# A change to a kernel

A Trainium2 kernel in Tile. Each change is traced through the code before it is run; then its result is given, and at the end why.

## The inputs

From the reference program:

~~~python
D_MODEL = 1024
BATCH = 1
SEQ = 512
DEPTH = 2
GRID_W = 64
CTX_LEN = 256
Q_BLOCK = 128
EPS = 1e-6
ROPE_BASE = 10000.0
H_A = 8
Q_LORA = 384
KV_LORA = 256
NOPE_A = 64
ROPE_A = 32
V_A = 64
H_B = 4
DH_B = 64
V_B = 2 * DH_B
D_FF = 2816
CONV_W = 3
QKV_B = H_B * 2 * DH_B
IN_W = Q_LORA + KV_LORA + ROPE_A + 3 * QKV_B + 2 * D_MODEL
N_EVEN = (DEPTH + 1) // 2
N_ODD = DEPTH // 2
POOL_WINDOWS = (2, 4, 8, 16)
POOL_GROUPS = 4
POOL_WIDTH = D_MODEL // 2
POOL_GDIM = POOL_WIDTH // POOL_GROUPS
SGU_GROUPS = 4
SGU_WIDTH = D_MODEL // 2
SGU_GDIM = SGU_WIDTH // SGU_GROUPS
SGU_CHUNK = 128
EVEN_IN = POOL_WIDTH + 2 * SGU_WIDTH
EVEN_MIX = POOL_WIDTH + SGU_WIDTH
NSA_HEADS = 8
NSA_KV_GROUPS = 2
NSA_HPG = NSA_HEADS // NSA_KV_GROUPS
NSA_HEAD_DIM = 64
NSA_WIDTH = NSA_HEADS * NSA_HEAD_DIM
NSA_KV_WIDTH = NSA_KV_GROUPS * NSA_HEAD_DIM
CMP_BLOCK = 32
CMP_STRIDE = 16
CMP_HIDDEN = 128
SEL_BLOCK = 64
SEL_TOPK = 16
WINDOW = 512
FORCE_SCORE = 1.0e4
ROPE_THETA = 500000.0
def setup_inputs(seed=0):
    out = dict(first_inputs(seed))
    for name, value in second_inputs(seed + 1).items():
        if name != "x":
            out[name + "_2"] = value
    return out
def setup_inputs(seed=0):
    import zlib
    import numpy as np
    out = dict(_drawn_inputs(seed))
    spreads = {}
    factors = {'g_mix': 8.0,
     'g_ffn': 3.745,
     'g_q': 8.0,
     'g_kv': 8.0,
     'lam_q1': 7.201,
     'lam_k1': 8.0,
     'lam_q2': 6.692,
     'lam_k2': 7.873,
     'g_sub': 8.0,
     'conv_b': 8.0,
     'ev_sgu_ln_b_2': 6.504,
     'od_cmp_k_pos_2': 8.0}
    for name, (base, spread) in spreads.items():
        noise = np.random.default_rng([zlib.crc32(name.encode()), seed]).standard_normal(out[name].shape)
        drawn = base * np.exp(spread * noise) if base else spread * noise
        out[name] = __import__('jax').numpy.asarray(drawn.astype(out[name].dtype))
    for name, factor in factors.items():
        out[name] = (out[name] * factor).astype(out[name].dtype)
    return out
~~~

## The kernel

This version passes the check below. Parts that the changes do not touch are left out, as marked.

~~~python
import contextlib
import itertools
import math
import numpy as np
import concourse.bass as bass
import concourse.tile as tile
from concourse import mybir
F32 = mybir.dt.float32
F32R = mybir.dt.float32r
I32 = mybir.dt.int32
BF16 = mybir.dt.bfloat16
AF = mybir.ActivationFunctionType
ALU = mybir.AluOpType
AX = mybir.AxisListType
PSUM = bass.MemoryType.PSUM
DRAM = bass.MemoryType.DRAM
D = 1024
KD = 8
T = 512
TC = 256
TJ = T + TC
L = 2
H_A, H_B = 8, 4
NFF = 22
# ... lines 25 to 27 left out
BLOCKS = [(0, 2), (2, 4), (6, 4), (10, 4), (14, 4), (18, 4)]
COLS = {}
# ... lines 30 to 63 left out
    for k0, nk in BLOCKS:
        step = 8 // nk
        for m0 in range(0, KD, step):
# ... lines 67 to 82 left out
    w_in, w_quk, w_va, w_br, w_out, w_up, w_down = [], [], [], [], [], [], []
# ... lines 84 to 113 left out
        w_br.append(np.stack([np.concatenate([ba[m], bb[m]], axis=1) for m in range(KD)]))
        w_out.append(np.stack(_mtiles(g["w_out"][l])))
        up = _mtiles(g["w_up"][l])
# ... lines 117 to 159 left out
    rows = np.concatenate([np.arange(h * 64, h * 64 + 64) for j in range(4) for h in (j, 4 + j)]
                          + [np.arange(512, 1024)])
# ... lines 162 to 194 left out
    rows, colsp = (t // 64).astype(np.float32), (t % 64).astype(np.float32)
# ... lines 196 to 202 left out
    ra = np.ones((128, TJ), np.float32)
# ... lines 204 to 228 left out
class Build:
    def __init__(self, nc, tc, io, stop=None):
        self.nc, self.tc, self.io, self.stop = nc, tc, io, stop
    def col(self, name, j=0, n=1):
        c0, _ = COLS[name]
# ... lines 234 to 236 left out
    def weights(self, ap, n=1024, spare=False, pool=False, raw=None):
        nc = self.nc
        if raw is None:
            raw = self.wp.tile([128, 1024], F32, name="wraw", tag="raw", bufs=self.nw[0])
            nc.sync.dma_start(raw[:, :n], ap)
        if spare and self.joint:
            hi, lo = (self.p6.tile([128, 2 * TJ], F32R, name="wspare", tag="u6", bufs=self.n6) for _ in range(2))
        elif spare:
            hi, lo = (self.p4.tile([128, 2 * T], F32R, name="wspare", tag="u4", bufs=self.n4) for _ in range(2))
        else:
            hi = self.wp.tile([128, 1024], F32R, name="whi", tag="whi", bufs=self.nw[1])
            lo = self.wp.tile([128, 1024], F32R, name="wlo", tag="wlo", bufs=self.nw[1])
        with self.ahead_by(self.W["pri"][self.phase]):
            nc.scalar.activation(hi[:, :n], raw[:, :n], AF.Copy)
            (nc.gpsimd if pool else nc.vector).tensor_sub(lo[:, :n], raw[:, :n], hi[:, :n].bitcast(F32))
        return hi, lo
    def ahead_by(self, n):
        return self.tc.high_priority(offset=n) if n else contextlib.nullcontext()
    def split(self, dst, src, rows=slice(0, 128), c=slice(None), scale=None, srows=None):
        nc = self.nc
        hi, lo = dst[rows, 0, c], dst[rows, 1, c]
        if scale is None:
            nc.scalar.activation(hi, src, AF.Copy)
            nc.vector.tensor_sub(lo, src, hi.bitcast(F32))
        else:
            nc.scalar.activation(hi, src, AF.Copy, scale=scale) if isinstance(scale, float) else \
                nc.scalar.activation(hi, src, AF.Identity, scale=scale)
            nc.vector.scalar_tensor_tensor(lo, src, scale, hi.bitcast(F32), op0=ALU.mult, op1=ALU.subtract)
    def mm(self, out, w, x, wcols, xcols, first, last, wrows=slice(0, 128), xrows=slice(0, 128)):
# ... lines 266 to 272 left out
    def rsqrt(self, sums, n, scale, eps, r=None):
# ... lines 274 to 292 left out
    def t3(self):
        return self.p3.tile([128, TJ], F32, name="t3", tag="t3", bufs=self.n3)
# ... lines 295 to 298 left out
    def psJ(self):
        return self.pp.tile([128, 1024], F32, name="psJ", tag="J", bufs=self.banks[0])
    def psM(self):
        return self.pp.tile([128, 512], F32, name="psM", tag="M", bufs=self.banks[1])
    @contextlib.contextmanager
    def psum(self, *banks):
        with self.tc.tile_pool(name="pp", bufs=1, space=PSUM) as pp:
            self.pp, self.banks = pp, banks
            yield
    def tt(self):
        return self.t3() if self.joint else self.t2()
    def uu(self):
        return self.u6() if self.joint else self.u4()
# ... lines 312 to 318 left out
    def out(self, n, apart=False):
        if n <= T:
            return [(self.bank(), 0, n)]
        if apart:
            return [(self.psM(), 0, T), (self.psM()[:, :n - T], T, n)]
        j = self.psJ()
        return [(j[:, :T], 0, T), (j[:, T:n], T, n)]
    def prods(self, units, K, cs, ks=range(KD), first=True, last=True):
        for i, k in enumerate(ks):
            x = self.parts(K[k])
            for pieces, w, w0 in units:
                wc = slice(w0 + k * 128, w0 + k * 128 + 128)
                for a, b in ((0, 0), (0, 1), (1, 0)):
                    for c in cs:
                        for ps, c0, c1 in pieces:
                            lo, hi = max(c.start, c0), min(c.stop, c1)
                            if lo < hi:
                                self.nc.tensor.matmul(ps[:, lo - c0:hi - c0], w[a][:, wc], x[b][:, lo:hi],
                                                      start=first and i == 0 and a == b,
                                                      stop=last and i == len(ks) - 1 and a == 1)
            yield
    @staticmethod
    def run_all(g):
        for _ in g:
            pass
    def beside(self, main, side):
        for _ in main:
# ... lines 346 to 348 left out
        ahead, self.ahead = self.ahead, []
        return [(pieces, ahead[i] if i < len(ahead) else self.weights(ap), 0) for i, (ap, pieces) in enumerate(zip(src, banks))]
    def banks5(self):
        js = [self.psJ() for _ in range(2)]
        return [[(js[i // 2][:, i % 2 * T:i % 2 * T + T], 0, T)] for i in range(4)] + [[(self.psM(), 0, T)]]
    def start(self, units, K, segs):
        tail, self.tail = self.tail, iter(())
        self.beside(itertools.chain(*(self.prods(units, K, [c]) for c in segs)), tail)
    def finish(self, units, K, ks, segs, take, chain, pace, nxt=(), end=None):
        nxt = iter(nxt)
# ... lines 359 to 370 left out
        self.tail = itertools.chain(chain(segs[1]), end() if end else ())
# ... lines 372 to 374 left out
    def square(self, st, x, c, last, scale=1.0):
# ... lines 376 to 382 left out
        first = c.start not in st["n"]
# ... lines 384 to 389 left out
        ps = self.psM()
# ... lines 391 to 397 left out
        row = self.psM()
# ... lines 399 to 408 left out
    def ada_block(self, l, j, cnd, raw, pool=False):
# ... lines 410 to 417 left out
    def step(self, n=1):
        for _ in range(n):
            if self.side is not None and next(self.side, self) is self:
                self.side = None
# ... lines 422 to 443 left out
        ps = self.psM()
# ... lines 445 to 449 left out
    def lin(self, ps, w, H, n, nk=KD, w0=0, wm=128, rows=128):
# ... lines 451 to 459 left out
    def gates(self, l, H, n, pre, out, apart=0):
# ... lines 461 to 465 left out
        def part(i, j, pieces, get):
            t = self.t3()
            def done(c0, c1, ps):
                nc.scalar.activation(t[:, c0:c1], ps, AF.Tanh, scale=0.5)
                if len(out) == j:
                    out.append(self.dp.tile([128, TJ], F32, name="gate", tag="gate", bufs=2 * KD))
                if c1 == pieces[-1][1]:
                    nc.scalar.dma_start(out[j][:, pieces[0][0]:c1], t[:, pieces[0][0]:c1])
            if get is not None:
                done(0, T, get)
                yield
            else:
                fetch(i + 1)
                yield from self.project(w.pop(i), H, n, done, pieces=pieces)
# ... lines 480 to 484 left out
        for i, (j, pieces) in enumerate(jobs):
# ... lines 486 to 488 left out
        V = [self.p6.tile([128, 6, heads, 2, 128 // heads], F32R, name="V", tag="u6", bufs=self.n6) for _ in range(4)]
        p = self.psJ()
        outs = [self.psM() for _ in range(4)] + [p[:, :512], p[:, 512:]]
# ... lines 492 to 507 left out
    def project(self, w, H, n, done, nk=KD, w0=0, pieces=((0, T), (T, TJ))):
        for c0, c1 in pieces:
            if c0 >= n:
                continue
            ps = self.psM()
            for k in range(nk):
                wc = slice(w0 + k * 128, w0 + k * 128 + 128)
                self.mm(ps[:, :c1 - c0], w, self.parts(H[k]), wc, slice(c0, c1), k == 0, k == nk - 1)
                yield
            done(c0, c1, ps[:, :c1 - c0])
    def spill(self, t, n):
        d = self.dp.tile([128, TJ], F32, name="heads", tag="heads", bufs=8)
        self.nc.gpsimd.dma_start(d[:, :n], t[:, :n])
        return d
# ... lines 522 to 536 left out
        ps = self.psM()
# ... lines 538 to 570 left out
        for half, r in ((0, lo), (1, up)):
# ... lines 572 to 578 left out
        for half, r, o in ((0, lo, up), (1, up, lo)):
# ... lines 580 to 589 left out
    def b_scores(self, l, h, nq):
        nc = self.nc
        b = self.b[h]
        scale = 64 ** -0.5
        L1 = b["l1"] = self.small()
        b["P"] = []
        wait = []
# ... lines 597 to 603 left out
        for t in range(4):
            c = self.small()
            P = [self.t3() for _ in range(2)]
            for i in range(2):
# ... lines 608 to 612 left out
                if i == 0 and wait:
                    join(*wait.pop())
                yield
            wait.append((t, c, P))
            b["P"].append(P[0])
        if nq > T:
            Pc = [self.t3() for _ in range(2)]
            for t in range(2):
# ... lines 621 to 629 left out
                join(*wait.pop())
                wait.append((4 + t, c, P))
                yield
            b["Pc"] = Pc[0]
        join(*wait.pop())
# ... lines 635 to 638 left out
        ob, sq = self.t3(), self.t3()
# ... lines 640 to 655 left out
        b.update(ob=ob, sq=sq)
# ... lines 657 to 659 left out
        ob, sq = b["ob"], b["sq"]
        ntt = nq // 128
        ps = self.psM()
# ... lines 663 to 680 left out
    def a_inputs(self, l, H, nq):
        nc = self.nc
        raw, acc2 = [], self.t3()
# ... lines 684 to 703 left out
        ps = self.psM()
        self.colsum(ps, acc2, 6)
        r = self.rsqrt(ps[:, :6], 6, 1.0 / 256, EPS)
        cq, acc = [], self.t3()
        yield from self.a_cq(l, 0, H, nq, cq, acc)
        row = self.psJ()
        self.rowcast(row, r, 6)
        ckv = []
# ... lines 712 to 723 left out
        ps = self.psM()
# ... lines 725 to 730 left out
    def a_cq(self, l, m, H, nq, cq, acc):
        nc = self.nc
        w = self.weights(self.io["w_in"][l, 28 + m])
        u, s = self.u6(), acc if m == 0 else self.t3()
        def done(c0, c1, ps):
            self.split(u, ps, c=slice(c0, c1), scale=self.col(f"g_q{l}", m))
# ... lines 737 to 739 left out
        yield from self.project(w, H, nq, done)
        cq.append(u)
    def a_project(self, l, p, nq):
        nc, a = self.nc, self.a
        w = self.weights(self.io["w_quk"][l, p])
        def done(c0, c1, ps):
# ... lines 746 to 752 stand in the diff
                    self.split(q, ps[:96], rows=slice(0, 96), c=slice(c0, c1))
                    return
# ... lines 755 to 763 stand in the diff
            for c0, c1 in keys:
                self.nc.tensor.matmul(ps[:, c0 - keys[0][0]:c1 - keys[0][0]], q[:96, x, qs:qs + 128],
                                      k[:96, y, c0:c1], start=i == 0, stop=i == 2)
    def a_scores(self, h, nq):
        nc, a = self.nc, self.a
        a["P"][h] = []
        for t in range(4):
            S = self.psJ()
            self.a_score(S, h, t * 128, self.LAT)
            c = self.small()
            P = self.t3()
# ... lines 775 to 782 left out
        if nq > T:
# ... lines 784 to 787 left out
            P = self.t3()
# ... lines 789 to 796 left out
                nc.gpsimd.tensor_scalar(pc, pc, c[:, 6 + t:7 + t], 1.0, op0=ALU.mult, op1=ALU.mult)
            a["Pc"][h] = P
            yield
# ... lines 800 to 807 stand in the diff
        def done(o, c0, c1):
            nc.scalar.activation(s[:64, c0:c1], o[64:128, :c1 - c0], AF.Copy)
            nc.vector.tensor_add(oa[r, c0:c1], o[0:64, :c1 - c0], s[:64, c0:c1])
        o = self.psM()
        for kt, pt in self.turns(a["P"][h]):
            for b in range(2 if pt is not None else 0):
                nc.tensor.matmul(o, V[:, kt, i], pt[:, b], start=kt == 0 and b == 0, stop=kt == 5 and b == 1)
            yield
        done(o, 0, T)
        if nq > T:
            o = self.psM()
            pt = self.turn_ctx(a["Pc"][h])
            for kt in range(2):
                for b in range(2):
                    nc.tensor.matmul(o[:, :TC], V[:, 4 + kt, i], pt[:, b, kt * 256:kt * 256 + 256],
# ... lines 823 to 829 stand in the diff
        live = [[0, i, *g] for i, g in enumerate(gens)]
        got = [None] * len(gens)
        while live:
            x = min(live, key=lambda x: x[4][0] + (x[4][1] - x[4][0]) * (x[0] + 0.5) / x[3] if len(x) > 4 else (x[0] + 0.5) / x[3])
            try:
                next(x[2])
                x[0] += 1
            except StopIteration as e:
                got[x[1]] = e.value
                live.remove(x)
        return got
    @staticmethod
    def part(gen, n):
        yield from itertools.islice(gen, n)
    def attention(self, l, H, nq, gates, per):
        io, weave = self.io, self.weave
        self.phase = 1
        V = weave((self.values(lambda k2: self.weights(io["w_in"][l, 16 + k2]), KD, H, 1), 20))[0]
        self.b_setup(nq)
        weave((self.b_project(l, 0, H, nq), 34))
        W = self.W
        ns, nv = (11, 8) if nq > T else (9, 7)
        for h in range(H_B):
            todo = [(self.b_scores(l, h, nq), ns, W["bs"])]
            if h:
                todo.append((self.b_values(l, h - 1, V[h - 1], nq), nv, W["bv"]))
            if h > 1:
                todo.append((self.b_norm(l, h - 2, nq), 2, W["bn"]))
            if h + 1 < H_B:
                todo.append((self.b_project(l, h + 1, H, nq), 34 if nq > T else 26, W["bp"]))
            else:
                inputs = self.a_inputs(l, H, nq)
                n = 97 if nq > T else 73
                todo.append((self.part(inputs, W["ai"]), W["ai"], W["aw"]))
            todo.append((self.part(gates, per * W["g"][l][1 + h]), per * W["g"][l][1 + h], W["gw"]))
            weave(*[x for x in todo if x[1]])
        weave((self.b_values(l, H_B - 1, V[H_B - 1], nq), nv, W["bw"]), (inputs, n - W["ai"]),
# ... lines 867 to 913 stand in the diff
            nc.sync.dma_start(ga[:, :n], G[2 * m][:, :n])
            nc.sync.dma_start(gb[:, :n], G[2 * m + 1][:, :n])
            for g, pieces in ((gb, pb), (ga, pa)):
                for ps, c0, c1 in pieces:
                    nc.vector.scalar_tensor_tensor(g[:, c0:c1], g[:, c0:c1], 1.0, ps, op0=ALU.add, op1=ALU.mult)
            nc.gpsimd.tensor_add(ga[:, :n], ga[:, :n], gb[:, :n])
# ... lines 920 to 931 stand in the diff
            gated(m, pa, pb)
        X, st = [], self.stat()
        def take(m, ps, c, last):
            nc.vector.scalar_tensor_tensor(X[m][:, c], ps, self.mod[c.start >= T][l][:, 16 + m:17 + m], X[m][:, c],
                                           op0=ALU.mult, op1=ALU.add)
            self.square(st, X[m][:, c], c, last)
        def unit(m):
            x = self.tt()
            xsrc(m, x)
            X.append(x)
            return self.weights(io["w_out"][l, m])
        def whole(m, pieces):
            for ps, c0, c1 in pieces:
# ... lines 945 to 948 left out
        pieces = [self.out(n, m) for m in range(2)]
        self.run_all(self.prods([(pieces[m], w[m], 0) for m in range(2)], M, full))
# ... lines 951 to 957 left out
        self.finish([(m, unit(m), 0) for m in range(5, KD)], M, range(KD), segs, take, chain(X, st), 4, nxt)
        return X
    def mod_chain(self, l, X, st, gain, sc, sh, H):
        nc = self.nc
        def chain(c):
# ... lines 963 to 972 left out
            row = self.spread(r, n)
# ... lines 974 to 981 left out
        return chain
    def conv_ffn(self, l, H, X, n, segs, segs2, take, chain, nxt, end=None):
        nc, io = self.nc, self.io
        full = [slice(0, n)]
        def conv(c, pieces):
            t = self.tt()
            for ps, c0, c1 in pieces:
                nc.scalar.activation(t[:, c0:c1], ps, AF.Identity, bias=self.col(f"conv_b{l}", c),
                                     scale=self.col(f"conv_w1{l}", c))
                nc.vector.scalar_tensor_tensor(t[:, c0 + 1:c1], ps[:, :-1], self.col(f"conv_w0{l}", c),
                                               t[:, c0 + 1:c1], op0=ALU.mult, op1=ALU.add)
                nc.vector.scalar_tensor_tensor(t[:, c0:c1 - 1], ps[:, 1:], self.col(f"conv_w2{l}", c),
# ... lines 994 to 1029 stand in the diff
                    for i in range(2):
                        m = m0 + i0 + i
# ... lines 1032 to 1038 stand in the diff
    def lambdas(self):
        nc = self.nc
        self.nlam, self.gsub = [], []
        for l in range(L):
            t = self.t3()
# ... lines 1044 to 1050 left out
            nc.vector.tensor_scalar(c[:, 5:6], c[:, 4:5], -li, None, op0=ALU.add)
# ... lines 1052 to 1054 left out
    def first_block(self):
        nc, tc, io = self.nc, self.tc, self.io
        self.phase = 0
# ... lines 1058 to 1062 left out
        def raw():
            return self.wp.tile([128, 1024], F32, name="araw", tag="raw", bufs=self.nw[0])
# ... lines 1065 to 1068 left out
        H = []
# ... lines 1070 to 1075 left out
        W = self.W
# ... lines 1077 to 1090 left out
            rows = self.p4.tile([128, 1024], F32, name="rows", tag="p4", bufs=self.n4)
# ... lines 1092 to 1142 left out
        ahead = lead(0)
        for ks in (range(4), range(4, KD)):
# ... lines 1145 to 1152 left out
        for l in range(L):
# ... lines 1154 to 1164 left out
            G, done, per = [], self.W["g"][l][0], 16 if n > T else 8
            if l == 0:
                gates = self.gates(l, H, n, pre, G, self.W["ap0"])
                lone = self.W["ap0"] - 3
                self.weave((self.part(gates, 3 + 8 * lone), 8 * lone), (lead(1), 8))
                done = done * 16 + 3 + lone - 3 - 16 * lone
                self.side = self.ada(0, sixths(2, 4, 3, 5), (0, 1), raw6)
            else:
                gates = self.gates(l, H, n, pre, G)
                done = 3 + (done - 3) * 8
            self.weave((self.part(gates, done), done), (self.side_steps(), 33))
            if l == 0:
# ... lines 1177 to 1186 stand in the diff
                    nc.sync.dma_start(x[:, T:], io["ctxT"][m])
                else:
                    nc.sync.dma_start(x[:, :T], xs[m])
# ... lines 1190 to 1193 left out
            X = self.merge(l, OA, G, n, *merge_b, xsrc, segs, norm, [io["w_up"][l, i] for i in range((1, 3)[l])])
            if l == 0:
                self.silus()
                self.side = itertools.chain(self.ada(1, sixths(1, 0), (0, 1), raw),
                                            self.ada(1, sixths(2, 4, 3, 5), (0,), raw))
                st = self.stat()
                Hn = []
                def take(m, ps, c, last):
# ... lines 1202 to 1210 left out
            else:
                S = self.entry(X)
                def take(m, ps, c, last):
# ... lines 1214 to 1221 left out
    def t2(self):
        return self.p2.tile([128, T], F32, name="t2", tag="t2", bufs=self.n2)
    def u4(self):
        return self.p4.tile([128, 2, T], F32R, name="u4", tag="u4", bufs=self.n4)
    def ps(self):
        return self.pp.tile([128, T], F32, name="ps", tag="ps", bufs=8)
# ... lines 1228 to 1232 left out
        S, st, st2 = self.state(), self.stat(), self.stat()
        H, rc = S["H"], S["rc"]
# ... lines 1235 to 1260 left out
        S = self.state() if pre else {}
# ... lines 1262 to 1285 left out
    HALVES = slice(0, TC), slice(TC, T)
    ALL = [slice(0, T)]
    def unit2(self, w, K, w0=0, nk=KD, ps=None):
        ps = self.bank() if ps is None else ps
        self.run_all(self.prods([([(ps, 0, T)], w, w0)], K, self.ALL, range(nk)))
        return ps
    def wide2(self, get, H, n, outs, per=2):
# ... lines 1293 to 1300 left out
    def out_proj(self, name, Y, X, post, pre, nxt, order=range(KD), first=None):
        nc = self.nc
        self.phase = 10
        M, st = {}, self.stat()
        def take(m, ps, c, last):
# ... lines 1306 to 1312 left out
        fresh = first is None
        first = first or [(self.bank(), self.weights(self.io[name][m])) for m in range(3)]
        w = {3: self.weights(self.io[name][3], spare=True)}
        self.run_all(self.prods([([(ps, 0, T)], w, 0) for ps, w in first], Y, self.ALL, order, fresh))
# ... lines 1317 to 1321 left out
        S = self.border(X, M, st, post, pre)
        self.finish([(m, w[m], 0) for m in range(4, KD)], Y, range(KD), self.HALVES, take, S["chain"], 3, nxt, S["end"])
        return S
    def gelu2(self, t, src):
        nc = self.nc
        s = self.t2()
# ... lines 1328 to 1331 left out
        nc.vector.scalar_tensor_tensor(s, s, 1 / 0.044715, src, op0=ALU.add, op1=ALU.mult)
        nc.scalar.activation(s, s, AF.Tanh, scale=0.044715 * c)
        nc.vector.scalar_tensor_tensor(t, s, 1.0, src, op0=ALU.add, op1=ALU.mult)
    def swiglu(self, l, S, X, post, pre, nxt, beside=iter(())):
        nc, io = self.nc, self.io
        H, row = S["H"], S["row"]
# ... lines 1338 to 1379 stand in the diff
        H, row, rc = S["H"], S["row"], S["rc"]
        self.phase = 7
        first = self.first_units([io["ev_in"][i] for i in range(5)], self.banks5())
        self.start(first, H, self.HALVES)
        consts = self.p4.tile([128, 2, T], F32, name="sgu", tag="u4", bufs=self.n4)
        bias, wraw = consts[:, 0], consts[:, 1]
        pinv, tril = self.t2(), self.t2()
# ... lines 1387 to 1391 left out
        for pieces, _, _ in first:
# ... lines 1393 to 1395 left out
        pooled, V, Y = [], [], []
# ... lines 1397 to 1431 left out
        def values(t):
            z, g = self.t2(), self.t2()
            nc.scalar.activation(z, pv[t], AF.Identity, scale=rc[:, t:t + 1])
            self.gelu2(g, z)
            st, c = self.small(), self.small()
            bn = self.sm.tile([128, 6], F32, name="bn", tag="bn", bufs=4)
            nc.vector.bn_stats(bn, g)
            nc.vector.bn_aggr(st[:, 0:2], bn)
            nc.vector.tensor_scalar(c[:, 0:1], st[:, 1:2], 0.25, 1e-5, op0=ALU.mult, op1=ALU.add)
            nc.gpsimd.tensor_tensor(c[:, 1:2], c[:, 0:1], self.mhalf[:, 0:1], op=ALU.pow)
            nc.vector.tensor_scalar(c[:, 2:3], c[:, 1:2], 0.5, None, op0=ALU.mult)
            nc.vector.tensor_scalar(g, g, st[:, 0:1], c[:, 2:3], op0=ALU.subtract, op1=ALU.mult)
            v = self.u4()
            self.split(v, g)
            V.append(v)
        pools = itertools.chain.from_iterable(pool(gi) for gi in range(4))
        js = [self.psJ() for _ in range(2)]
        pv = [js[t // 2][:, (t % 2) * T:(t % 2) * T + T] for t in range(4)]
        ws = None
        for k, _ in enumerate(self.wide2(lambda k: self.weights(io["ev_in"][8 + k]), H, 512, pv)):
# ... lines 1452 to 1465 left out
        js = [self.psJ() for _ in range(2)]
# ... lines 1467 to 1532 left out
        nc, io = self.nc, self.io
        a = self.p4.tile([128, 1024], F32, name="cmpin", tag="u4", bufs=self.n4)
        S = a[:, :528].rearrange("p (g m) -> p g m", g=2)
# ... lines 1536 to 1549 left out
        for half in range(2):
# ... lines 1551 to 1554 left out
        ps = self.psM()
        for half in range(2):
# ... lines 1557 to 1573 left out
    def nsa_keys(self, t):
        nc = self.nc
        K = [self.u4() for _ in range(2)]
# ... lines 1577 to 1584 left out
        nc, io = self.nc, self.io
        H, row, rc = S["H"], S["row"], S["rc"]
# ... lines 1587 to 1591 left out
            def query(ps):
                t = self.rope2(ps, cos, sin, mask)
                q = self.u4()
                for g in range(2):
                    r, o = slice(g * 64, g * 64 + 64), slice(64 - g * 64, 128 - g * 64)
                    nc.scalar.activation(q[r, g], t[r], AF.Copy)
                    nc.vector.tensor_sub(q[o, g], t[r], q[r, g].bitcast(F32))
                    a["Q"][g * 4 + j] = q[:, g]
# ... lines 1600 to 1605 left out
        js = [self.psJ() for _ in range(2)]
        pv = [js[t // 2][:, (t % 2) * T:(t % 2) * T + T] for t in range(4)]
        yield from self.wide2(vv, H, 280, pv, per=3)
        rch = self.small()
        nc.vector.tensor_scalar(rch[:, :4], rc, 0.5, None, op0=ALU.mult)
        V = a["V"] = [self.p4.tile([128, 4, 2, 2, 64], F32R, name="V", tag="u4", bufs=self.n4) for _ in range(2)]
# ... lines 1612 to 1632 left out
        nc, io = self.nc, self.io
        w2 = self.weights(io["cmp_w2"], 192)
        ps = self.psM()
# ... lines 1636 to 1675 left out
        nc.scalar.activation(s, s, AF.Exp, scale=64 ** -0.5)
# ... lines 1677 to 1693 left out
        scale = 64 ** -0.5
        full = [self.t2() for _ in range(5)]
# ... lines 1696 to 1744 left out
                    nc.tensor.matmul(o[:, q0:], a["V"][br][:, kt, g], u[:, b, q0:], start=False, stop=not x and b == 1)
# ... lines 1746 to 1829 left out
    def odd_mixer(self, S, X, post, pre, nxt):
# ... lines 1831 to 1850 left out
        def blocks():
            got = [None] * 2
            def compress(i, src):
                got[i] = yield from self.compress(i, src)
            k, v = compress(0, kt), compress(1, vt)
            for _ in range(W["lag"]):
                yield next(k)
            for _ in k:
                yield next(v, None)
            yield from v
            yield from self.nsa_blocks(*got)
            for g in range(2):
                yield from self.nsa_compressed(g)
# ... lines 1864 to 1880 left out
        for i, h in enumerate(order):
            todo = [(self.nsa_scores(h), 4, W["ns"])]
# ... lines 1883 to 1891 left out
        K = [None] * KD
# ... lines 1893 to 1900 left out
        units = [(self.bank(), self.weights(io["od_out"][m])) for m in range(3)]
# ... lines 1902 to 1907 left out
        return X, self.out_proj("od_out", K, X, post, pre, nxt, (3,), units)
    def second_block(self, X, S):
        nc, io = self.nc, self.io
        S = self.even_mixer(S, X, "ln_mix_post0", "ln_ffn_pre0", [io["ffn_gu"][0, i] for i in range(3)])
# ... lines 1912 to 1916 left out
        X, S = self.odd_mixer(S, X, "ln_mix_post1", "ln_ffn_pre1", [io["ffn_gu"][1, i] for i in range(3)])
        if self.stop == "mix1":
            return X
# ... lines 1920 to 1931 stand in the diff
            setattr(self, n, t)
        self.avg = self.cp2.tile([128, 128], F32, name="avg")
        nc.vector.memset(self.avg, 1.0 / 128)
        self.kc = self.cp2.tile([128, 2, 64], F32R, name="kc")
        self.gate = self.cp2.tile([128, 8, 3, 4], F32, name="gate")
        causal = self.t2()[:, :128]
# ... lines 1938 to 1957 left out
    def run(self):
        nc, tc, io = self.nc, self.tc, self.io
        with tc.tile_pool(name="cp", bufs=1) as cp, tc.tile_pool(name="sm", bufs=1) as sm, \
                tc.tile_pool(name="dp", bufs=1, space=DRAM) as dp, \
                tc.tile_pool(name="wp", bufs=1) as wp:
# ... lines 1963 to 1996 left out
~~~

## The check

Each version is built for the chip and then run in the instruction-level simulator with its race detector on. The run must end, and the outputs must be finite and agree with the reference within bounds. A version can fail by a data race, a semaphore race, a deadlock, NaN or inf, wrong values, a read of memory that it has not written, or a refusal by the build. The simulator fills memory that was never written with NaN and refuses most reads of bytes that still belong to an earlier tile. Tile gives a tile its slot at its first write; tiles of one tag take their slots in the order in which the code first writes them, while other ready work may be reordered; a deadlock over slots is found when the kernel is built.

## Change 1, to the kernel above

~~~diff
--- before.py
+++ after.py
@@ -746,7 +746,15 @@
             for i in range(2):
                 self.split(a["kb"][(2 * p + i) % 4], ps[i * 64:i * 64 + 64], rows=slice(0, 64), c=slice(c0, c1))
         yield from self.project(w, a["ckv"], TJ, done, nk=2, w0=768)
-        for i in range(2):
+        late = []
+        def steps(gen):
+            for _ in gen:
+                for x in late:
+                    x[0] -= 1
+                while late and late[0][0] <= 0:
+                    late.pop(0)[1]()
+                yield
+        def query(i):
             t, s, q = self.t3(), self.t3(), self.u6()
             def done(c0, c1, ps):
                 if c0:
@@ -755,9 +763,12 @@
                 nc.vector.tensor_mul(t[:96, :T], ps[:96], self.rope_a[:96, :T])
                 nc.vector.tensor_mul(s[64:96, :T], ps[96:128], self.rope_a[96:128, :T])
                 nc.gpsimd.tensor_add(t[64:96, :T], t[64:96, :T], s[64:96, :T])
-                self.split(q, t[:96, :T], rows=slice(0, 96), c=slice(0, T))
-            yield from self.project(w, a["cq"], nq, done, nk=3, w0=384 * i)
+                late.append([self.W["late"], lambda: self.split(q, t[:96, :T], rows=slice(0, 96), c=slice(0, T))])
             a["q"][2 * p + i] = q
+            yield from steps(self.project(w, a["cq"], nq, done, nk=3, w0=384 * i))
+        for i in range(2):
+            yield from query(i)
+        yield from steps(range(self.W["late"]))
     def a_score(self, ps, h, qs, keys):
         q, k = self.a["q"][h], self.a["kb"][h % 4]
         for i, (x, y) in enumerate(((0, 0), (0, 1), (1, 0))):
@@ -800,8 +811,9 @@
     def a_values(self, h, V, nq):
         nc, a = self.nc, self.a
         i = h % 2
+        stay = nq == T and h // 2 == H_A // 2 - 1
         if i == 0:
-            a["oa"] = self.t3()
+            a["oa"] = self.wp.tile([128, 1024], F32, name="oa", tag="raw", bufs=self.nw[0]) if stay else self.t3()
         oa = a["oa"]
         r = slice(i * 64, i * 64 + 64)
         s = self.t3()
@@ -823,7 +835,7 @@
                                      start=kt == 0 and b == 0, stop=kt == 1 and b == 1)
             done(o, T, TJ)
         if i == 1:
-            a["o"][h // 2] = self.spill(oa, nq)
+            a["o"][h // 2] = (oa,) if stay else self.spill(oa, nq)
         yield
     @staticmethod
     def weave(*gens):
@@ -867,47 +879,68 @@
               (self.b_norm(l, H_B - 2, nq), 2, W["bn"]))
         self.run_all(gates)
         self.phase = 2
-        weave((self.a_project(l, 0, nq), 16), (self.b_norm(l, H_B - 1, nq), 2, W["bn"]))
-        V = weave((self.values(lambda k2: self.weights(io["w_va"][l]), 2, self.a["ckv"], 2), 10))[0]
+        projects = itertools.chain.from_iterable(self.a_project(l, p, nq) for p in range(4))
+        n = (16 if nq > T else 10) + W["late"]
+        weave((self.part(projects, n), n), (self.b_norm(l, H_B - 1, nq), 2, W["bn"]))
+        V = weave((self.values(lambda k2: self.weights(io["w_va"][l]), 2, self.a["ckv"], 2), 10, (0, 1)),
+                  (self.part(projects, round(n * W["va"])), n * W["va"] or 1, (0, 1)))[0]
         ns, nv = (5, 8) if nq > T else (4, 8)
+        done = round(n * W["va"])
         for h in range(H_A):
             todo = [(self.a_scores(h, nq), ns, W["as"])]
             if h:
                 todo.append((self.a_values(h - 1, V[(h - 1) // 2], nq), nv, W["av"]))
-            if h % 2 == 1 and h + 1 < H_A:
-                todo.append((self.a_project(l, (h + 1) // 2, nq), 16 if nq > T else 10, W["ap"]))
+            k = max(round(n * W["aps"][h]) - done, 0)
+            done += k
+            if k:
+                todo.append((self.part(projects, k), k, W["ap"]))
             weave(*todo)
+        self.run_all(projects)
         OB = [b["o"] for b in self.b]
-        merge_b = weave((self.merge_b(l, OB, nq), 5), (self.a_values(H_A - 1, V[3], nq), nv))[0]
-        return self.a["o"], OB, merge_b
-    W = {"bs": (0, 0.9), "bv": (0.1, 0.8), "bp": (0.1, 0.9), "bn": (0.1, 0.6), "g": ((16, 0, 0, 0, 0), (3, 4, 3, 3, 3)), "gw": (0, 1), "ap0": 6, "ada": 0, "ai": 60, "aw": (0.2, 1), "bw": (0.1, 1), "as": (0, 0.8),
-         "av": (0.1, 1), "ap": (0, 0.8), "rp": (27, 14, 13, 14, 13, 14, 13, 0, 0), "ra": (8, 5, 8, 5, 8, 5, 8, 5),
+        merge_b = weave((self.merge_b(l, OB, nq), 9 if nq > T else 1 + 4 * W["pb"], W["mb"][l]),
+                        (self.a_values(H_A - 1, V[3], nq), nv, (0, 1)))[0]
+        return self.a["o"], merge_b
+    W = {"bs": (0, 0.9), "bv": (0.1, 0.8), "bp": (0.1, 0.9), "bn": (0.1, 0.6), "g": ((16, 0, 0, 0, 0), (3, 4, 3, 3, 3)), "gw": (0, 1), "ap0": 6, "ada": 0, "ai": 60, "aw": (0.2, 1), "bw": (0.1, 1), "as": (0, 0.7),
+         "av": (0.1, 1), "ap": (0, 0.8), "late": 4, "lead": {4: (0, 0, 0, 0, 0, 0), 5: (0, 1, 0, 0, 0, 0), 6: (0, 1, 0, 0, 0, 0)}, "then": 1, "pb": 3, "mb": ((0, 1), (0.2, 1.4)), "va": 0.3, "aps": (0.5, 1, 1.5, 2, 2.5, 3, 3, 3), "rp": (27, 14, 13, 14, 13, 14, 13, 0, 0), "ra": (8, 5, 8, 5, 8, 5, 8, 5),
          "bl": (0.3, 1), "lag": 4, "mp": (), "up": (1, 1, 1), "nxt": 2, "pri": (0, 0, 0, 0, 0, 0, 0, 0, 120, 0, 0), "ns": (0, 0.8), "nv": (0.1, 1), "raw": (0, 1), "rpw": (0, 1)}
     def fetch_heads(self, src, n):
         out = []
         for d in src:
-            t = self.tt()
-            self.nc.sync.dma_start(t[:, :n], d[:, :n])
+            if isinstance(d, tuple):
+                t, = d
+            else:
+                t = self.tt()
+                self.nc.sync.dma_start(t[:, :n], d[:, :n])
             u = self.uu()
             self.split(u, t[:, :n], c=slice(0, n))
             out.append(u)
         return out
     def merge_b(self, l, OB, n):
         ob = self.fetch_heads(OB, n)
-        w = [self.weights(self.io["w_br"][l, m]) for m in range(2)]
         if n > T:
             pb = [self.out(n) for _ in range(2)]
         else:
-            j = self.psJ()
-            pb = [[(j[:, i * T:i * T + T], 0, T)] for i in range(2)]
-        yield
-        yield from self.prods([(pb[i], w[i], 512) for i in range(2)], ob, [slice(0, n)], range(4))
-        return ob, w, pb
+            js = [self.psJ() for _ in range(2)]
+            pb = [[(js[i // 2][:, i % 2 * T:i % 2 * T + T], 0, T)] for i in range(self.W["pb"])]
+        w = [self.weights(self.io["w_br"][l, m], spare=m == 3) for m in range(len(pb))]
+        yield
+        for i in range(len(pb)):
+            yield from self.prods([(pb[i], w[i], 512)], ob, [slice(0, n)], range(4))
+        return ob if n > T else OB, w, pb
     def merge(self, l, OA, G, n, ob, w2, pb2, xsrc, segs, chain, nxt):
         nc, io = self.nc, self.io
         full = [slice(0, n)]
         self.phase = 3
-        oa = self.fetch_heads(OA, n)
+        ks = range(4)
+        if l == L - 1:
+            self.second_pools()
+            ks = (3, 0, 1, 2)
+        oa = [None] * 4
+        for k in ks:
+            oa[k], = self.fetch_heads([OA[k]], n)
+        if l == L - 1:
+            self.second_consts()
+            w2[3:] = [self.weights(io["w_br"][l, 3]) for _ in w2[3:]]
         M = []
         def gated(m, pa, pb):
             ga, gb = self.tt(), self.tt()
@@ -920,12 +953,18 @@
             u = self.uu()
             self.split(u, ga[:, :n], c=slice(0, n), scale=0.5)
             M.append(u)
-        pa2 = [self.out(n, True) for _ in range(2)]
-        self.run_all(self.prods([(pa2[i], w2[i], 0) for i in range(2)], oa, full, range(4)))
-        for m in range(2):
+        lead = len(w2)
+        pa2 = [self.out(n, True) if n > T else [(self.psM(), 0, T)] for _ in range(lead)]
+        self.run_all(self.prods([(pa2[i], w2[i], 0) for i in range(min(lead, 3))], oa, full, ks))
+        ahead = []
+        if l == L - 1:
+            ahead = [self.weights(io["w_br"][l, lead + i], spare=True) for i in range(2)]
+            ob = self.fetch_heads(ob, n)
+        self.run_all(self.prods([(pa2[i], w2[i], 0) for i in range(3, lead)], oa, full, ks))
+        for m in range(lead):
             gated(m, pa2[m], pb2[m])
-        for m in range(2, KD):
-            w = self.weights(io["w_br"][l, m])
+        for m in range(lead, KD):
+            w = ahead.pop(0) if ahead else self.weights(io["w_br"][l, m])
             pa, pb = self.out(n, m % 2), self.out(n, m % 2)
             self.run_all(self.prods([(pb, w, 512)], ob, full, range(4)))
             self.run_all(self.prods([(pa, w, 0)], oa, full, range(4)))
@@ -994,36 +1033,16 @@
                                                t[:, c0:c1 - 1], op0=ALU.mult, op1=ALU.add)
             return t
         self.phase = 4 + l
+        W = self.W
         banks = [self.out(n, i == 2) for i in range(3)] if n > T else self.banks5()
         first = self.first_units([io["w_up"][l, i] for i in range(len(banks))], banks)
+        then = [] if self.joint else [self.weights(io["w_up"][l, len(banks) + i], spare=True) for i in range(W["then"])]
         self.start(first, H, segs)
-        unit = 0
-        for k0, nk in BLOCKS:
-            hid = []
-            for j in range(k0, k0 + nk):
-                ts = []
-                for half in range(2):
-                    if first:
-                        pieces = first.pop(0)[0]
-                    else:
-                        w = self.weights(io["w_up"][l, 2 * j + half])
-                        self.step(2)
-                        pieces = self.out(n, half)
-                        self.run_all(self.prods([(pieces, w, 0)], H, full))
-                    ts.append(conv(j + half * NFF, pieces))
-                ta, tb = ts
-                s = self.tt()
-                nc.scalar.activation(s[:, :n], ta[:, :n], AF.Tanh, scale=0.5)
-                nc.vector.scalar_tensor_tensor(s[:, :n], s[:, :n], 1.0, ta[:, :n], op0=ALU.add, op1=ALU.mult)
-                nc.vector.tensor_mul(s[:, :n], s[:, :n], tb[:, :n])
-                u = self.uu()
-                self.split(u, s[:, :n], c=slice(0, n), scale=0.5)
-                hid.append(u)
+        units = itertools.count()
+        def down(nk, hid):
             step = 8 // nk
-            tail = k0 + nk == NFF
-            for m0 in range(0, 0 if tail else KD, step):
-                w = self.weights(io["w_down"][l, unit])
-                unit += 1
+            for m0 in range(0, KD, step):
+                w = self.weights(io["w_down"][l, next(units)])
                 for i0 in range(0, step, 2):
                     outs = [(self.out(n, i), w, (i0 + i) * nk * 128) for i in range(2)]
                     self.run_all(self.prods(outs, hid, full, range(nk)))
@@ -1032,7 +1051,38 @@
                         for ps, c0, c1 in outs[i][0]:
                             nc.vector.scalar_tensor_tensor(X[m][:, c0:c1], ps, self.mod[c0 >= T][l][:, 40 + m:41 + m],
                                                            X[m][:, c0:c1], op0=ALU.mult, op1=ALU.add)
-        self.finish(self.halves(io["w_down"][l], unit), hid, range(4), segs2, take, chain, 2, nxt, end)
+        def hidden(j):
+            ts = []
+            for half in range(2):
+                if first:
+                    pieces = first.pop(0)[0]
+                else:
+                    w = then.pop(0) if then else self.weights(io["w_up"][l, 2 * j + half])
+                    self.step(2)
+                    pieces = self.out(n, half)
+                    self.run_all(self.prods([(pieces, w, 0)], H, full))
+                ts.append(conv(j + half * NFF, pieces))
+            ta, tb = ts
+            s = self.tt()
+            nc.scalar.activation(s[:, :n], ta[:, :n], AF.Tanh, scale=0.5)
+            nc.vector.scalar_tensor_tensor(s[:, :n], s[:, :n], 1.0, ta[:, :n], op0=ALU.add, op1=ALU.mult)
+            nc.vector.tensor_mul(s[:, :n], s[:, :n], tb[:, :n])
+            u = self.uu()
+            self.split(u, s[:, :n], c=slice(0, n), scale=0.5)
+            return u
+        hid = self.blocks(hidden, down)
+        self.finish(self.halves(io["w_down"][l], next(units)), hid, range(4), segs2, take, chain, 2, nxt, end)
+    def blocks(self, hidden, down):
+        wait = []
+        for i, (k0, nk) in enumerate(BLOCKS):
+            hid = []
+            for j in range(nk):
+                if j == self.W["lead"][self.phase][i]:
+                    while wait:
+                        down(*wait.pop())
+                hid.append(hidden(k0 + j))
+            wait.append((nk, hid))
+        return hid
     def halves(self, src, unit):
         w = [self.weights(src[unit + i], spare=i == 3) for i in range(4)]
         return [(2 * i + h, w[i], 512 * h) for i in range(4) for h in range(2)]
@@ -1177,10 +1227,7 @@
                 for name in ("rope_bc", "rope_bs", "rope_a"):
                     nc.sync.dma_start(getattr(self, name), io[name])
                 self.lambdas()
-            OA, OB, merge_b = self.attention(l, H, n, gates, per)
-            if l == L - 1:
-                self.second_pools()
-                merge_b = self.fetch_heads(OB, n), *merge_b[1:]
+            OA, merge_b = self.attention(l, H, n, gates, per)
             def xsrc(m, x):
                 if l == 0:
                     nc.sync.dma_start(x[:, :T], io["xT"][m])
@@ -1338,42 +1385,43 @@
         self.phase = 6
         M, st = [self.t2() for _ in range(KD)], self.stat()
         first = self.first_units([io["ffn_gu"][l, i] for i in range(5)], self.banks5())
+        then = [self.weights(io["ffn_gu"][l, 5 + i], spare=True) for i in range(self.W["then"])]
         self.start(first, H, self.HALVES)
         def take(m, ps, c, last):
             nc.vector.tensor_add(M[m][:, c], M[m][:, c], ps)
             self.square(st, M[m][:, c], c, last)
-        unit = 0
-        for k0, nk in BLOCKS:
-            hid = []
-            for j in range(k0, k0 + nk):
-                pg, pu = (first.pop(0)[0][0][0] if first else self.unit2(self.weights(io["ffn_gu"][l, 2 * j + i]), H)
-                          for i in range(2))
-                next(beside, None)
-                s, g = self.t2(), self.t2()
-                nc.vector.tensor_mul(g, pg, row)
-                nc.scalar.activation(s, g, AF.Tanh, scale=0.5)
-                nc.vector.scalar_tensor_tensor(s, s, 1.0, g, op0=ALU.add, op1=ALU.mult)
-                nc.vector.tensor_mul(g, pu, row)
-                nc.vector.tensor_mul(s, s, g)
-                u = self.u4()
-                self.split(u, s, scale=0.5)
-                hid.append(u)
+        units = itertools.count()
+        fresh = set(range(KD))
+        def down(nk, hid):
             step = 8 // nk
-            tail = k0 + nk == NFF
-            for m0 in range(0, 0 if tail else KD, step):
-                w = self.weights(io["ffn_dn"][l, unit])
-                unit += 1
+            for m0 in range(0, KD, step):
+                w = self.weights(io["ffn_dn"][l, next(units)])
                 outs = [self.bank() for _ in range(step)]
                 self.run_all(self.prods([([(ps, 0, T)], w, i * nk * 128) for i, ps in enumerate(outs)], hid, self.ALL,
                                         range(nk)))
-                for i, ps in enumerate(outs):
-                    if k0 == 0:
-                        nc.scalar.activation(M[m0 + i], ps, AF.Copy)
+                for m, ps in enumerate(outs, m0):
+                    if m in fresh:
+                        fresh.discard(m)
+                        nc.scalar.activation(M[m], ps, AF.Copy)
                     else:
-                        nc.vector.tensor_add(M[m0 + i], M[m0 + i], ps)
+                        nc.vector.tensor_add(M[m], M[m], ps)
+        def hidden(j):
+            pg, pu = (first.pop(0)[0][0][0] if first else
+                      self.unit2(then.pop(0) if then else self.weights(io["ffn_gu"][l, 2 * j + i]), H) for i in range(2))
+            next(beside, None)
+            s, g = self.t2(), self.t2()
+            nc.vector.tensor_mul(g, pg, row)
+            nc.scalar.activation(s, g, AF.Tanh, scale=0.5)
+            nc.vector.scalar_tensor_tensor(s, s, 1.0, g, op0=ALU.add, op1=ALU.mult)
+            nc.vector.tensor_mul(g, pu, row)
+            nc.vector.tensor_mul(s, s, g)
+            u = self.u4()
+            self.split(u, s, scale=0.5)
+            return u
+        hid = self.blocks(hidden, down)
         self.run_all(beside)
         S = self.border(X, M, st, post, pre)
-        self.finish(self.halves(io["ffn_dn"][l], unit), hid, range(4), self.HALVES, take, S["chain"], 2, nxt, S["end"])
+        self.finish(self.halves(io["ffn_dn"][l], next(units)), hid, range(4), self.HALVES, take, S["chain"], 2, nxt, S["end"])
         return S
     def even_mixer(self, S, X, post, pre, nxt):
         nc, io = self.nc, self.io
@@ -1920,12 +1968,14 @@
         self.swiglu(1, S, X, "ln_ffn_post1", None, ())
         return X
     def second_pools(self):
-        nc, tc, io = self.nc, self.tc, self.io
+        tc = self.tc
         self.first.close()
         self.joint = False
         self.n2, self.n4 = 22, 30
         new = lambda name: self.second.enter_context(tc.tile_pool(name=name, bufs=1))
         self.p2, self.p4, self.cp2 = new("q2"), new("q4"), new("qc")
+    def second_consts(self):
+        nc, io = self.nc, self.io
         for n, shape in (("cmp_mask", [128, 128]), ("cmp_valid", [128, 4]), ("cmp_pos", [128, 32])):
             t = self.cp2.tile(shape, F32, name=n)
             nc.sync.dma_start(t, io[n])
~~~

### Trace

**Step 1. Hunks in order.**
- `a_project`: query split deferred through `late`; touches `t3`, `u6`, `psM`.
- `a_values`: for `stay`, `oa` comes from tag `raw` in `wp` and is returned as `(oa,)`, not spilled.
- `attention`: four projections chained and metered by `aps`/`va`; touches `kb[..%4]`, `q`, `psM` beside `values`. It returns two values.
- `fetch_heads`, `merge_b`, `merge`: tuple entries; three units in two `psJ` for n == T; `second_pools`/`second_consts` moved inside; order `ks`; `ahead` in `u4`.
- `conv_ffn`, `swiglu`: `blocks`, `then`, a `units` counter, `fresh`.
- Caller and `second_pools`: unpacking and split.

**Step 2. Does every deferred split run, with its own tiles?** `t`, `s`, `q` are locals of `query(i)`, so each lambda binds its own.

For nq == T, query 0 yields 3 times and then `done` appends [4]. Query 1's three yields bring it to 1. Query 1's `done` appends another [4]. `steps(range(4))` pops the first on trip 1 and the second on trip 4, before that trip's yield.

For nq > T the entry appears after three yields, and three context yields leave 1. Query 1's first yield pops query 0's, and the final range pops the other. `late` ends empty in both cases.

The context branch writes columns from T on, and the deferred split writes 0:T, so `q` is complete.

**Step 3. Yield counts.** Keys give 2 pieces × nk=2 = 4. Queries give 2×6=12 or 2×3=6, plus 4 late: 20 or 14. `n = (16 if nq > T else 10) + W["late"]` equals exactly that, so `part(projects, n)` ends with p=0 finished.

**Step 4. Can p=2 overwrite `kb[0]` before head 0 is scored, or can a score come before its q?** Cumulative progress after p=0 is round(0.3n) = 6 or 4, then n·aps: 10,20,30,40,50,60 or 7,14,21,28,35,42.
- p=1 finishes within h=1; scores 2 are first issued at h=2.
- p=2 begins in h=2 and writes `kb[0]`, `kb[1]`, after scores 0 and 1.
- p=3 begins in h=4 and writes `kb[2]`, `kb[3]`, after scores 2 and 3; it ends in h=5, before scores 6.

Program order is right at every boundary, and the tracked dependencies follow program order.

**Step 5. Slots for `q` and `t3`.** In h=0 no q of p=1 is written: the first deferred split falls on trip 11 (nq > T) or later than trip 7 (T). At h=1, q1, q2 and q3 are live, three as in the old odd heads. For nq == T, t of query 0 overlaps t of query 1, one extra `t3`, while that layer keeps no `Pc`. `n3` and `n6` are left out, so a total cannot be formed.

**Step 6. `values` takes four `psM` and one `psJ`, and a projection now runs beside it. Deadlock?** `values` needs four M, and `banks5` needs two J of two banks each, so with eight banks the split is J=2, M=4. A project `psM` may have to wait for one of the four.

The matmuls of `values` read `w_va` and `ckv`, not anything the project produces, so they can be scheduled ahead while the project waits. In reverse, if a project piece gets a slot first, its matmuls and its splits into `kb` need nothing from `values`. Only 6 or 4 trips run, so no q competes with V for first writes in `u6`. There is no cycle.

**Step 7. `merge_b` at n == T holds both J until `gated`, which needs `oa[3]` from the `a_values(7)` woven beside it. Does `a_values` need a J?** It allocates `psM` for `o`; the body of `turns` is left out. At n > T, `merge_b` already holds two `psJ` through `out(n)` beside the same `a_values`, and its `gated` waits on the same result. With only two J slots, a J inside `turns` would block there too. The three units lie in separate halves, so each has its own bank for `start`.

The weave counts are 1+2·4=9 and 1+4·3=13.

**Step 8. `oa` in `raw`.** First write is in `a_values(6)` during h=7. Rows 0:64 and 64:128 of columns 0:512 are written by heads 6 and 7; `fetch_heads` reads `[:, :512]`. `wp` outlives `self.first.close()`. One raw slot is held until the split in `merge`; the three `w_br` loads rotate through the rest and do not need `oa` released. `nw` is left out.

**Step 9. `merge` for l == 1.** `second_pools` sets `joint` False before any fetch, so `t2`/`u4` are used. `ks = (3,0,1,2)` passes through `prods`, where start hangs on i == 0 and the weight columns on k. `w2[3:]` is empty. `pa2` takes three `psM` of four. `range(3, lead)` is empty, and `prods` with no units issues nothing. `ob` is the DRAM list and is fetched before the m loop; `OB` tiles are still held.

`ahead` holds units 3 and 4, and the loop pops them at m=3 and m=4. `u4` peak is about oa 4 + ob 4 + ahead 4 + M 8 = 20 of 30.

For l == 0, lead is 2 and `ob` is already fetched.

Two places are hidden: whether the tail of `second_consts` uses `tc`, and whether lines 1190 to 1193 allocate tiles before `merge`. No guess is made at either.

**Step 10. FFN.** `down` runs for blocks 0 to 4: 2 + 4·4 = 18 units, so `halves` gets 18, the old number. With lead 1 at block 1, `hidden(2)` runs first: half 0 takes `first[4]`, half 1 takes `then`, loaded from index 5 = 2·2+1. In joint mode `then` is empty and lead is 0. Keys 4, 5, 6 match the phases set.

`fresh` covers all eight m in block 0's `down`, which always comes first, so `M` is copied before it is added to. The last block's `hid` is returned without a `down`, as `finish` requires.

**Step 11. Weighing.** No printed line yields a wrong index, an unwritten read or a cycle. The riskiest new access is the projection's `kb` write in h=2 and h=4, closed by `aps` with `n` counted in step 4. Next is the shared `psM` beside `values`, closed because neither side depends on the other. Unseen slot counts and the moved constants leave some risk of a build failure. A pass is expected.

Verdict before the run: it passes the check (chance of passing: 80 in 100).

### Result

The version passed the check.

## Why change 1 passed

A near version was refused by the build:

~~~text
AssertionError: assertion failed: matches!(ap.space(py)?, MemoryType::SB | MemoryType::PSUM)
  line 847, in weave: next(x[2])
  line 919, in merge_b: ob = self.fetch_heads(OB, n)
  line 915, in fetch_heads: self.split(u, t[:, :n], c=slice(0, n))
  line 259, in split: nc.scalar.activation(hi, src, AF.Copy)
~~~

From that version to this one (the hunks that bear on the fault; 5 others are left out):

~~~diff
--- before.py
+++ after.py
@@ -836,5 +836,5 @@
             done(o, T, TJ)
         if i == 1:
-            a["o"][h // 2] = oa if stay else self.spill(oa, nq)
+            a["o"][h // 2] = (oa,) if stay else self.spill(oa, nq)
         yield
     @staticmethod
@@ -902,11 +902,11 @@
         return self.a["o"], merge_b
     W = {"bs": (0, 0.9), "bv": (0.1, 0.8), "bp": (0.1, 0.9), "bn": (0.1, 0.6), "g": ((16, 0, 0, 0, 0), (3, 4, 3, 3, 3)), "gw": (0, 1), "ap0": 6, "ada": 0, "ai": 60, "aw": (0.2, 1), "bw": (0.1, 1), "as": (0, 0.7),
-         "av": (0.1, 1), "ap": (0, 0.8), "late": 4, "pb": 3, "mb": ((0, 1), (0.2, 1.4)), "va": 0.3, "aps": (0.5, 1, 1.5, 2, 2.5, 3, 3, 3), "rp": (27, 14, 13, 14, 13, 14, 13, 0, 0), "ra": (8, 5, 8, 5, 8, 5, 8, 5),
+         "av": (0.1, 1), "ap": (0, 0.8), "late": 4, "lead": {4: (0, 0, 0, 0, 0, 0), 5: (0, 1, 0, 0, 0, 0), 6: (0, 1, 0, 0, 0, 0)}, "then": 1, "pb": 3, "mb": ((0, 1), (0.2, 1.4)), "va": 0.3, "aps": (0.5, 1, 1.5, 2, 2.5, 3, 3, 3), "rp": (27, 14, 13, 14, 13, 14, 13, 0, 0), "ra": (8, 5, 8, 5, 8, 5, 8, 5),
          "bl": (0.3, 1), "lag": 4, "mp": (), "up": (1, 1, 1), "nxt": 2, "pri": (0, 0, 0, 0, 0, 0, 0, 0, 120, 0, 0), "ns": (0, 0.8), "nv": (0.1, 1), "raw": (0, 1), "rpw": (0, 1)}
     def fetch_heads(self, src, n):
         out = []
         for d in src:
-            if isinstance(d, bass.AP):
-                t = d
+            if isinstance(d, tuple):
+                t, = d
             else:
                 t = self.tt()
~~~

The easiest place to break is the choice in `fetch_heads` between an entry still in SBUF and one spilled to DRAM. `spill` returns a tile of `self.dp`, opened with `space=DRAM`; only the last pair of the T-wide layer stays on chip, as `oa`.

The near version returned the bare `oa` and tested `isinstance(d, bass.AP)`. Its build stopped in `merge_b` → `fetch_heads(OB, n)` → `split` at `nc.scalar.activation(hi, src, AF.Copy)`, asserting that the operand is in SB or PSUM. The else branch makes `t` an SBUF tile, so the test must have accepted a `spill` result as well: `t = d` skipped `dma_start` and handed DRAM to ScalarE. That the DRAM tile counts as a `bass.AP` is inferred from this; its class is not printed.

Here `(oa,) if stay else self.spill(oa, nq)` marks the resident tile with a tuple, and `if isinstance(d, tuple)` is true for that entry alone; the other entries take the load. The deciding rule, from the message, is that this operand must be in SBUF or PSUM. The printed `W` line also adds `lead` and `then`, which `conv_ffn`, `swiglu` and `blocks` read; these come after the `merge_b` where the near build ended. The five hunks left out are not printed, so nothing is said of them.

The trace in hindsight. The pass was reached by closing the projection order (step 4: cumulative 10 to 60 or 7 to 42 rechecks), the late splits, the yield counts and the 18 `units`. What the near run broke on was hardly examined: step 1 notes "tuple entries" and step 8 the slot, but no step asks how `fetch_heads` separates a DRAM entry from an SBUF one. Steps 5 and 8 left `n3`, `n6`, `nw` open; step 6's "J=2, M=4" was inferred from `banks5` and `values`, and step 7 leaned on the unseen body of `turns`. The result settles these doubts for the build and the simulator, including the unseen tail of `second_consts`.

To carry over. When a list starts to mix DRAM spills with tiles kept in SBUF, check that the test choosing between load and direct use separates them by an explicit mark, since a class test may accept both.
